# A change to a kernel

A Trainium2 kernel in Tile. Each change is traced through the code before it is run; then its result is given, and at the end why.

## The inputs

From the reference program:

~~~python
D_MODEL = 1024
BATCH = 1
SEQ = 1024
DEPTH = 1
GRID_W = 64
CTX_LEN = 256
N_HEADS = 8
HEAD_DIM = 64
ATTN_W = N_HEADS * HEAD_DIM
WIN_ROWS_MAX = 8
WIN_COLS = 16
FOURIER_GROUPS = 4
FOURIER_GROUP_DIM = 64
FOURIER_W = FOURIER_GROUPS * FOURIER_GROUP_DIM
CONV_W = 256
CONV_K = 31
N_BRANCHES = 3
NORM_EPS = 1e-6
IN_SIZES = (ATTN_W,) * 4 + (FOURIER_W,) * 2 + (CONV_W,) * 3 + (D_MODEL,) * N_BRANCHES
IN_W = sum(IN_SIZES)
kernel_name = 'hybrid_natten_fourier_conformer_prefix_block'
_drawn_inputs = setup_inputs
def setup_inputs(seed: int = 0) -> dict:
    key = jax.random.key(seed)
    ks = jax.random.split(key, 20)
    def nrm(k, shape, s):
        return jax.random.normal(k, shape, jnp.float32) * s
    return {
        'x': nrm(ks[0], (BATCH, SEQ, D_MODEL), 1.0),
        'c': nrm(ks[1], (BATCH, D_MODEL), 1.0),
        'ctx': nrm(ks[2], (BATCH, CTX_LEN, D_MODEL), 1.0),
        'c_ctx': nrm(ks[3], (D_MODEL,), 1.0),
        'w_mod': nrm(ks[4], (DEPTH, D_MODEL, 3 * D_MODEL), 0.5 * D_MODEL ** -0.5),
        'b_mod': nrm(ks[5], (DEPTH, 3 * D_MODEL), 0.01),
        'g_pre': 1.0 + nrm(ks[6], (DEPTH, D_MODEL), 0.02),
        'g_post': 1.0 + nrm(ks[7], (DEPTH, D_MODEL), 0.02),
        'w_in': nrm(ks[8], (DEPTH, D_MODEL, IN_W), D_MODEL ** -0.5),
        'rpb': nrm(ks[9], (DEPTH, N_HEADS, 2 * WIN_ROWS_MAX - 1, 2 * WIN_COLS - 1), 0.5),
        'w_four': nrm(ks[10], (DEPTH, FOURIER_W, FOURIER_W), FOURIER_W ** -0.5),
        'conv_dw': nrm(ks[11], (DEPTH, CONV_K, CONV_W), CONV_K ** -0.5),
        'conv_db': nrm(ks[12], (DEPTH, CONV_W), 0.01),
        'conv_ln_g': 1.0 + nrm(ks[13], (DEPTH, CONV_W), 0.02),
        'conv_ln_b': nrm(ks[14], (DEPTH, CONV_W), 0.01),
        'w_pw': nrm(ks[15], (DEPTH, CONV_W, CONV_W), CONV_W ** -0.5),
        'p_attn': nrm(ks[16], (DEPTH, ATTN_W, D_MODEL), ATTN_W ** -0.5),
        'p_four': nrm(ks[17], (DEPTH, FOURIER_W, D_MODEL), FOURIER_W ** -0.5),
        'p_conv': nrm(ks[18], (DEPTH, CONV_W, D_MODEL), CONV_W ** -0.5),
        'w_out': nrm(ks[19], (DEPTH, D_MODEL, D_MODEL), D_MODEL ** -0.5),
    }
def setup_inputs(seed=0):
    import zlib
    import numpy as np
    out = dict(_drawn_inputs(seed))
    spreads = {}
    factors = {'b_mod': 5.172,
     'g_pre': 6.523,
     'g_post': 25.982,
     'rpb': 5.323,
     'conv_db': 50.985,
     'conv_ln_g': 39.654,
     'conv_ln_b': 64.0}
    for name, (base, spread) in spreads.items():
        noise = np.random.default_rng([zlib.crc32(name.encode()), seed]).standard_normal(out[name].shape)
        drawn = base * np.exp(spread * noise) if base else spread * noise
        out[name] = jnp.asarray(drawn.astype(out[name].dtype))
    for name, factor in factors.items():
        out[name] = (out[name] * factor).astype(out[name].dtype)
    return out
~~~

## The kernel

This version passes the check below. Parts that the changes do not touch are left out, as marked.

~~~python
import math
from contextlib import ExitStack
import numpy as np
import concourse.bass as bass
import concourse.tile as tile
from concourse import mybir
from concourse._compat import with_exitstack
from concourse.masks import make_identity
F32 = mybir.dt.float32
F32R = mybir.dt.float32r
BF16 = mybir.dt.bfloat16
AF = mybir.ActivationFunctionType
ALU = mybir.AluOpType
PSUM = bass.MemoryType.PSUM
DRAM = bass.MemoryType.DRAM
P = 128
D = 1024
T = 1024
TC = 256
KT = D // P
EPS = 1e-6
NEG = -1.0e30
GW = 64
ROWS = T // GW
CONV_K = 31
PADL = CONV_K // 2
RPB_R0 = 5
RPB_ROWS = 26
RPB_PITCH = 32
Q0, K0, V0, GA0, UF0, GF0, CA0, CB0, GC0, SA0, SF0, SC0 = (
    0, 512, 1024, 1536, 2048, 2304, 2560, 2816, 3072, 3328, 4352, 5376,
)
COL_BSH, COL_BSC, COL_GPRE, COL_C, COL_DB, COL_LG, COL_LB, COL_DW = 0, 8, 16, 24, 32, 34, 36, 38
NCOL = COL_DW + 2 * CONV_K
def dap(ap, offset, dims):
    return bass.AP(tensor=ap.tensor, offset=ap.offset + offset, ap=dims)
def f32(ap):
    return ap.bitcast(F32)
@with_exitstack
def block_kernel(ctx: ExitStack, tc: tile.TileContext, x, ctxt, cvec, cctx, wmodt, wgate,
                 rows2, cols, w_in, rpbp, w_four, w_pw, pst, w_out, masks, bdc, bds, dcos, dsin, out):
    nc = tc.nc
    pe, act, dve, pool, sp = nc.tensor, nc.scalar, nc.vector, nc.gpsimd, nc.sync
    def after(later, earlier):
        tc.add_manual_dep(later.ins, earlier.ins.name,
                          mybir.DependencyInfo(mybir.DependencyClass.NoSync, mybir.DependencyReason.DATA),
                          reason="issue order")
    def pools(stack, **kw):
        return stack.enter_context(tc.tile_pool(reuse_waits="tile", **kw))
    dpool = ctx.enter_context(tc.tile_pool(name="dpool", bufs=1, space=DRAM))
    vd = dpool.tile([T + TC, D], F32, name="vd")
    fcd = dpool.tile([8, P, T], F32, name="fcd")
    thd = dpool.tile([16, P, T], F32, name="thd")
    rsd = dpool.tile([1, T], F32, name="rsd")
    wsd = dpool.tile([8, P, 1024], F32, name="wsd")
    cst = ctx.enter_context(tc.tile_pool(name="cst", bufs=1))
    wp = ctx.enter_context(tc.tile_pool(name="wp", bufs=2))
    hstack = ctx.enter_context(ExitStack())
    hp = pools(hstack, name="hp", bufs=1)
    colt = cst.tile([P, NCOL], F32, name="colt")
    sp.dma_start(colt, cols)
    ident = cst.tile([P, P], F32, name="ident")
    make_identity(nc, ident)
    mhalf = cst.tile([P, 1], F32, name="mhalf")
    pool.memset(mhalf, -0.5)
    ones = cst.tile([P, P], F32, name="ones")
    pool.memset(ones, 1.0)
    hb = cst.tile([P, 4], F32, name="hb")
# ... lines 69 to 75 stand in the diff
    held = []
    state = {"raw": 0, "spl": 0}
    def wreq(ap, k, n, parts=1, lo=None):
        wq.append([ap, k, n, None, None, None, parts, lo])
        return len(wq) - 1
    def emit_raw(i):
        while state["raw"] <= min(i, len(wq) - 1):
            e = wq[state["raw"]]
            t = wp.tile([P, e[1], e[2]], F32, tag="raw", bufs=2, name=f"raw{state['raw']}")
            sp.dma_start(t, e[0])
            e[3] = t
            state["raw"] += 1
    def emit_split(i):
        while state["spl"] <= min(i, len(wq) - 1):
            j = state["spl"]
            emit_raw(j)
            e = wq[j]
# ... lines 93 to 103 stand in the diff
                for op, prev in zip(ops, held):
                    after(op, prev)
            state["spl"] += 1
    def wget(i):
        emit_split(i)
        emit_raw(i + 1)
        emit_split(i + 1)
        emit_raw(i + 2)
        return wq[i][4], wq[i][5]
    def wcol(c0, parts=1):
        return wreq(w_in[:, c0:c0 + P].rearrange("(k p) c -> p k c", p=P), KT, P, parts)
    def mm3(ps, wh, wl, mh, ml, start, stop, **kw):
        pe.matmul(ps, wh, mh, start=start, stop=False, **kw)
        pe.matmul(ps, wh, ml, start=False, stop=False, **kw)
        pe.matmul(ps, wl, mh, start=False, stop=stop, **kw)
    def tokens_half(pm, wh, wl, half):
        ps = pm.tile([P, 512], F32, tag="m", name="ps")
        s = slice(half * 512, half * 512 + 512)
        for k in range(KT):
            mm3(ps, wh[:, k], wl[:, k], hh[k][:, s], hl[k][:, s], k == 0, k == KT - 1)
            if k % 2 == 1 and k < KT - 1:
                yield None
        yield ps
    def run(gen):
        ps = None
        for v in gen:
            if v is not None:
                ps = v
        return ps
    def wv(ch, kk):
        return wreq(w_in[kk * 512:(kk + 1) * 512, V0 + ch * 256:V0 + ch * 256 + 256]
                    .rearrange("(k p) c -> p k c", p=P), 4, 256, 2)
    def wdft(m, ch):
        return wreq(m[:, ch * 256:(ch + 1) * 256].rearrange("(k p) c -> p k c", p=P), 4, 256, 2)
    i_s = [[0, 0, 0] for _ in range(8)]
    i_v, i_kc, i_dft = [[0, 0], [0, 0]], [0] * 4, [[0, 0], [0, 0]]
    i_uf = [wcol(UF0 + c * P, 4) for c in range(2)]
    i_cb1 = wcol(CB0 + P)
    for n in range(2):
        for i in range(2):
            i_v[n][i] = wv(n, i)
            i_kc[2 * n + i] = wcol(K0 + (2 * n + i) * P)
    for n in range(4):
        i_dft[n // 2][n % 2] = wdft((dcos, dsin)[n % 2], n // 2)
        if n < 3:
            i_s[n][1] = wcol(SF0 + n * P, 2)
    i_k, i_q, i_ga = [0] * 4, [0] * 4, [0] * 4
    i_k[0], i_q[0] = wcol(K0), wcol(Q0)
    i_s[3][1] = wcol(SF0 + 3 * P)
    i_k[1] = wcol(K0 + P)
    i_p = [0] * 8
    plan = [["s0", "s1", "q1", "s2"], ["k2", "g0", "q2", "s3"], ["k3", "g1", "q3", "s4"],
            ["g2", "s5", "g3", "s6"]]
    for what in sum(plan, []) + ["s7"]:
        n = int(what[1])
        if what[0] == "k":
            i_k[n] = wcol(K0 + n * P)
        elif what[0] == "q":
            i_q[n] = wcol(Q0 + n * P)
        elif what[0] == "g":
            i_ga[n] = wcol(GA0 + n * P)
        else:
            i_s[n][2] = wcol(SC0 + n * P)
    i_f = [wcol(SF0 + d * P) for d in (4, 5)]
    pairs = []
# ... lines 169 to 188 stand in the diff
    pz = pools(stm, name="pz", bufs=2)
    pst0 = pools(st, name="pst0", bufs=2, space=PSUM)
    ps0 = pools(st, name="ps0", bufs=1, space=PSUM)
    sman = ExitStack()
    sman.enter_context(tc.manual_schedule(engines={
        mybir.EngineType.PE, mybir.EngineType.Activation, mybir.EngineType.DVE, mybir.EngineType.Pool,
        mybir.EngineType.SP}))
    H = (slice(0, 512), slice(512, 1024))
    def wide(tag, name):
        return wp.tile([P, KT, P], F32, tag=tag, name=name).rearrange("p k c -> p (k c)")
    def row_load(src, tag):
        r = wide("wlo", f"sr_{tag}")[0:1]
        sp.dma_start(r, src)
        return r, p0.tile([P, D], F32, name=f"sb_{tag}")
    def row_act(b, h, ps):
        act.activation(b[:, H[h]], ps, AF.Tanh, scale=0.5)
    def row_end(b, h, ps):
        dve.scalar_tensor_tensor(out=b[:, H[h]], in0=b[:, H[h]], scalar=1.0, in1=ps, op0=ALU.add, op1=ALU.mult)
    def row_half(r, b, h):
        ps = pst0.tile([P, 512], F32, tag="tp", name="ps")
        pe.matmul(ps, ones[0:1, :], r[:, H[h]], start=True, stop=True)
        row_act(b, h, ps)
        row_end(b, h, ps)
    wts = {}
    def load_mod(kt):
        wts[kt] = []
        for s in range(2):
            if kt < 5:
                t = pz.tile([P, D], F32, tag="wmod", name="wt", bufs=NB)
            else:
                t = p0.tile([P, D], F32, tag=f"x{2 * (kt - 5) + s}", name="wt")
            sp.dma_start(t, wmodt[s * D + kt * P:s * D + (kt + 1) * P, :])
            wts[kt].append(t)
    def modulation(kt, row, av, sv, which=(0, 1)):
        m = pz.tile([P, 1], F32, tag="mm", name="m")
        for s in which:
            jk = pz.tile([P, D], F32, tag="junk", name="jk", bufs=1)
            dve.tensor_tensor_reduce(out=jk, in0=wts[kt][s], in1=row, scale=0.5,
                                     scalar=colt[:, 8 * s + kt:8 * s + kt + 1],
                                     op0=ALU.mult, op1=ALU.add, accum_out=m if s else sv[:, kt:kt + 1])
        if 1 in which:
            dve.scalar_tensor_tensor(out=av[:, kt:kt + 1], in0=m, scalar=1.0,
                                     in1=colt[:, COL_GPRE + kt:COL_GPRE + kt + 1], op0=ALU.add, op1=ALU.mult)
    def norm_load(src, i, pl):
        xt = pl.tile([P, D], F32, tag=f"x{i}", name=f"x{i}")
        sp.dma_start(xt, src[i * P:(i + 1) * P, :])
        return xt
    def norm_scale(xt, pl, jp, jtag, eng=None):
        jk = jp.tile([P, D], F32, tag=jtag, name="sq", bufs=1)
        ms = pl.tile([P, 1], F32, tag="ms", name="ms", bufs=3)
        if eng is dve:
            dve.tensor_tensor_reduce(out=jk, in0=xt, in1=xt, scale=1.0 / D, scalar=EPS, op0=ALU.mult,
                                     op1=ALU.add, accum_out=ms)
        else:
            ss = pl.tile([P, 1], F32, tag="ss", name="ss", bufs=3)
            act.activation(jk, xt, AF.Square, accum_out=ss)
            dve.tensor_scalar(out=ms, in0=ss, scalar1=1.0 / D, scalar2=EPS, op0=ALU.mult, op1=ALU.add)
        rs = pl.tile([P, 1], F32, tag="rs", name="rs", bufs=3)
        pool.tensor_tensor(out=rs, in0=ms, in1=mhalf, op=ALU.pow)
        return lambda: dve.tensor_scalar(out=xt, in0=xt, scalar1=rs, scalar2=None, op0=ALU.mult)
    av = cst.tile([P, KT], F32, name="av")
# ... lines 250 to 254 left out
    c_ps = [[ps0.tile([P, 512], F32, name=f"c{c}_{h}") for h in range(2)] for c in range(3)]
    def w0_load(k):
        w0[k] = [pz.tile([P, 384], F32, tag="w0r", name="wr", bufs=3)]
        sp.dma_start(w0[k][0], w_in[k * P:(k + 1) * P, CA0:CA0 + 384])
    def w0_split(k):
        w0[k] += [pz.tile([P, 384], F32R, tag=f"w0{x}", name=f"w0{x}", bufs=3) for x in "hl"]
        split(*w0[k])
    xT = {}
    def turn(k, h):
# ... lines 264 to 266 left out
        if h == 0:
            if k < 6:
                xT[k] = wide(("raw", "whi", "wlo")[k // 2], f"xT{k}")
# ... lines 270 to 273 left out
        act.copy(xT[k][:, H[h]], tp)
    h32s = {}
    def h_mod(k, h, eng):
        t = h32s[k, h] = pz.tile([P, 512], F32, tag="h32", name="h32", bufs=3)
        src = xT[k][:, H[h]]
# ... lines 279 to 283 left out
    def h_split(k, h, eng=None):
        split(h32s.pop((k, h)), hh[k][:, H[h]], hl[k][:, H[h]], eng)
# ... lines 286 to 288 left out
    def c_part(k, h):
        _, wh, wl = w0[k]
        for lo in range(2):
            for c in range(3):
                cs = slice(c * P, (c + 1) * P)
                if lo:
                    pe.matmul(c_ps[c][h], wh[:, cs], hl[k][:, H[h]], start=False, stop=k == KT - 1)
                else:
                    pe.matmul(c_ps[c][h], wh[:, cs], hh[k][:, H[h]], start=k == 0, stop=False)
                    pe.matmul(c_ps[c][h], wl[:, cs], hh[k][:, H[h]], start=False, stop=False)
# ... lines 299 to 313 left out
    for h in range(2):
        pe.matmul(c_ps[1 + h][1], ones[0:1, :], xrow[0][:, H[h]], start=True, stop=True)
# ... lines 316 to 377 left out
    for k in range(2, KT):
# ... lines 379 to 384 left out
        if k == 4:
            emit_raw(1)
        if k == KT - 1:
            emit_split(0)
# ... lines 389 to 403 left out
    u = [cv.tile([P, T + CONV_K - 1], F32, name=f"u{c}") for c in range(2)]
    cacc = [cva.tile([P, T], F32, name=f"cacc{c}") for c in range(2)]
    for c in range(2):
        pool.memset(u[c][:, 0:PADL], 0.0)
        pool.memset(u[c][:, PADL + T:], 0.0)
# ... lines 409 to 415 left out
    def conv_gen(c):
        for k in range(CONV_K):
            w = dwt[:, c * CONV_K + k:c * CONV_K + k + 1]
            if k == 0:
                dve.tensor_scalar(out=cacc[c], in0=u[c][:, 0:T], scalar1=w,
                                  scalar2=colt[:, COL_DB + c:COL_DB + c + 1], op0=ALU.mult, op1=ALU.add)
            else:
                tc.keep_in_program_order(dve.scalar_tensor_tensor(
                    out=cacc[c], in0=u[c][:, k:k + T], scalar=w, in1=cacc[c], op0=ALU.mult, op1=ALU.add))
# ... lines 425 to 435 left out
    def taps(n):
        for _ in range(n):
# ... lines 438 to 447 left out
    yf = [hcp.tile([P, T], F32, name=f"yf{m}") for m in range(2)]
    fa = pools(bx, name="fa", bufs=1)
    uts = [fa.tile([P, T], F32, tag=f"fold{c}", name=f"ut{c}") for c in range(2)]
# ... lines 451 to 455 left out
    def defer(n, f):
        if now[0] is None:
            f()
        else:
            later.append((now[0] + n, f))
# ... lines 461 to 467 left out
    def gate_tile(wi, pmx, tmp, pre, post):
        wh, wl = wget(wi)
        for h in range(2):
            for ps in tokens_half(pmx, wh, wl, h):
# ... lines 472 to 481 left out
    def col_tile(wi, use):
        wh, wl = wget(wi)
        for h in range(2):
            for v in tokens_half(pm, wh, wl, h):
# ... lines 486 to 488 left out
    def value_part(ch, wi, tiles):
        wh, wl = wget(i_v[ch][wi])
        for t in range(10):
            for kk in range(4):
# ... lines 493 to 497 left out
                mm3(tiles[t // 2][:, t % 2], lh, ll, wh[:, kk], wl[:, kk], k == 0 and t % 2 == 0,
                    k == KT - 1, skip_group_check=True)
            yield
            if wi == 1 and t % 2 == 1:
                for i in range(2):
# ... lines 503 to 506 left out
                    sp.dma_start(vd[(t - 1 + i) * P:(t + i) * P, ch * 512:(ch + 1) * 512],
                                 f32(vs.rearrange("p a b c -> p (a b c)")))
    def context_keys(p):
        wh, wl = wget(i_kc[p])
        ps = pm.tile([P, 256], F32, tag="m", name="ps")
        for k in range(KT):
            mm3(ps, wh[:, k], wl[:, k], ch_[k], cl_[k], k == 0, k == KT - 1)
# ... lines 514 to 517 left out
    def dft_part(ch, i, eo):
        wh, wl = wget(i_dft[ch][i])
        eo.append(pm.tile([P, 2, 256], F32, tag="m", name="eo"))
        for m in range(2):
            ms = slice(m * P, (m + 1) * P)
            for k in range(4):
                mm3(eo[i][:, m], ae[i][0][:, k, ms], ae[i][1][:, k, ms], wh[:, k], wl[:, k], k == 0, k == 3)
# ... lines 525 to 527 left out
        for m in range(2):
# ... lines 529 to 534 left out
            if ch == 0:
                dve.tensor_tensor(out=yf[m][:, T - 1:T - 256:-1], in0=es[:, 1:], in1=pso[:, 1:], op=ALU.add)
            else:
                dve.tensor_tensor(out=yf[m][:, T - 256:T - 512:-1], in0=es, in1=pso, op=ALU.add)
                pool.tensor_copy(yf[m][:, 512:513], edge[m][:, 1:2])
    def put_th(row):
        def use(h, v):
            th = gt.tile([P, 512], F32, tag="gth", name="th")
            act.activation(th, v, AF.Tanh, scale=0.5)
            sp.dma_start(thd[row][:, h * 512:h * 512 + 512], th)
        return use
    hb2 = {}
    def main_b():
# ... lines 548 to 550 left out
        for ch in range(2):
            tiles = [pm.tile([P, 2, 256], F32, tag="m", name="ps") for _ in range(5)]
# ... lines 553 to 561 left out
        for m in range(2):
            sp.dma_start(fcd[4 + m], yf[m])
    main = main_b()
    tap = {"rate": 0.0, "acc": 0.0}
    def adv(n):
        for _ in range(n):
# ... lines 568 to 579 left out
    for k in range(KT):
# ... lines 581 to 586 left out
        split(h32, ch_[k], cl_[k])
# ... lines 588 to 593 left out
    def half_load(src, shape, tag, bp, b2, rtag=None):
        r = b2.tile(shape, F32, tag=rtag or f"cr{tag}", name=f"r_{tag}", bufs=2 if rtag else 1)
        sp.dma_start(r, src)
        hi = bp.tile(shape, F32R, name=f"h_{tag}")
        lo = bp.tile(shape, F32R, name=f"l_{tag}")
        split(r, hi, lo)
        return hi, lo
# ... lines 601 to 603 left out
    ef, of, alt = [], [], []
    def fold(c):
# ... lines 606 to 608 left out
        rev = ut[:, T - 1:512:-1]
# ... lines 610 to 615 left out
        split(e32, eh, el)
        split(o32, oh, ol)
        ef.append((eh, el))
        of.append((oh, ol))
    def fold_alt(c):
# ... lines 621 to 624 left out
        dve.tensor_tensor(out=df, in0=ut[:, 0:T:2], in1=ut[:, 1:T:2], op=ALU.subtract)
        dve.tensor_reduce(out=a32[:, 1:2], in_=df, axis=mybir.AxisListType.X, op=ALU.add)
        ah, al = bp.tile([P, 2], F32R, name=f"ah{c}"), bp.tile([P, 2], F32R, name=f"al{c}")
        split(a32, ah, al)
        alt.append((ah, al))
# ... lines 630 to 634 left out
    for si, (bh_, bl_) in enumerate(((bch, bcl), (bsh, bsl))):
        for k in range(2):
# ... lines 637 to 639 left out
            lo = fa.tile([P, 256], F32R, name=f"wcl{si}{k}")
            split(ps, hi, lo, dve)
            wch[si][k] = (hi, lo)
            adv(2)
    ae = []
    for si, (f, nm) in enumerate(((ef, "a"), (of, "b"))):
        fh = fa.tile([P, 4, 256], F32R, tag="fold0" if si else "foldbh", name=f"{nm}h")
        fl = fa.tile([P, 4, 256], F32R, tag="fold1" if si else "foldbl", name=f"{nm}l")
        for n in range(4):
# ... lines 649 to 652 left out
            split(ps, fh[:, n], fl[:, n], dve)
# ... lines 654 to 656 left out
        ae.append((fh, fl))
    edge = []
    for m in range(2):
# ... lines 660 to 666 left out
        edge.append(ed)
        adv(2)
    for _ in main:
# ... lines 670 to 691 left out
    def bias_base(p, a, h_, ty):
        t = a1.tile([P, 12, 32], F32, tag=f"braw{h_}{ty}", name="braw")
        off = (2 * p + h_) * RPB_ROWS * RPB_PITCH + (RPB_R0 - 4 * a) * RPB_PITCH - 8 * ty
        sp.dma_start(t.rearrange("p a b -> p (a b)"),
# ... lines 696 to 701 left out
    def k_tile(p):
        kst = a1.tile([P, 2, T], F32R, tag="kst", name="kst", bufs=2)
        wh, wl = wget(i_k[p])
        for h in range(2):
            for v in tokens_half(pm, wh, wl, h):
# ... lines 707 to 710 left out
    def q_tile(p):
        wh, wl = wget(i_q[p])
        for h in range(2):
            qd = a1.tile([P, 2, 2, 4, P], F32R, tag="qd", name="qd", bufs=3)
            for v in tokens_half(pm, wh, wl, h):
# ... lines 716 to 731 left out
            kv[p][1].append(qd)
        vc = a1.tile([P, 2, 256], F32R, tag="vc", name="vc", bufs=2)
        sp.dma_start(f32(vc), vd[T:T + TC, p * 256:(p + 1) * 256].rearrange("(b p) e -> p b e", p=P))
# ... lines 735 to 752 left out
    yc = [bp.tile([P, T], F32, name=f"yc{m}") for m in range(2)]
    vs8 = bp.tile([P, 8], F32, name="vs8")
    halves = [slice(h * 512, h * 512 + 512) for h in range(2)]
    def split_ln(src):
        hi = b2.tile([P, 512], F32R, tag="lnh", name="hi", bufs=4)
        lo = b2.tile([P, 512], F32R, tag="lnl", name="lo", bufs=4)
        split(src, hi, lo)
        return hi, lo
    cs = [[split_ln(cacc[c][:, s]) for c in range(2)] for s in halves]
    sqs = [[], []]
    for h, s in enumerate(halves):
# ... lines 764 to 768 left out
        for c in range(2):
# ... lines 770 to 772 left out
            sqs[h].append(split_ln(t))
# ... lines 774 to 784 left out
    sp.dma_start(rsd.rearrange("o (t p) -> p (o t)", p=P), rs8)
    rsb = bp.tile([P, T], F32, name="rsb")
    sp.dma_start(rsb, dap(rsd[0:1, 0:1], 0, [[0, P], [1, T]]))
    adv(7)
    zz = []
    for h, s in enumerate(halves):
        zz.append([])
        for c in range(2):
# ... lines 793 to 799 left out
            zz[h].append(split_ln(z))
    for h, s in enumerate(halves):
        adv(4)
        for m in range(2):
# ... lines 804 to 808 left out
            if h == 1:
                sp.dma_start(fcd[6 + m], yc[m])
    for _ in main:
# ... lines 812 to 816 left out
    attn = [aop.tile([P, T], F32, tag="attn", name="attn0", bufs=2)]
    a2 = pools(ats, name="a2", bufs=2)
    def s_tile(d):
        wh, wl = wget(i_s[d][2])
        for h in range(2):
            for v in tokens_half(pm, wh, wl, h):
                if v is not None:
                    th = a2.tile([P, 512], F32, tag="gth", name="th")
                    act.activation(th, v, AF.Tanh, scale=0.5)
                    sp.dma_start(thd[d][:, h * 512:h * 512 + 512], th)
                yield
    th3 = []
    def ga_tile(p):
        if p == 3:
            wh, wl = wget(i_ga[p])
            for h in range(2):
                for ps in tokens_half(pm, wh, wl, h):
# ... lines 834 to 839 left out
                th3.append(th)
# ... lines 841 to 843 left out
        sp.dma_start(fcd[p], attn[p])
    FILL = {"k": k_tile, "q": q_tile, "s": s_tile, "g": ga_tile}
    live = {}
# ... lines 847 to 854 left out
    def scores(p, a, j, h_):
# ... lines 856 to 858 left out
        r0 = 4 * a
        if h_ == 0:
            vt = a2.tile([P, 3, 256], F32R, tag="vt", name="vt", bufs=2)
            for g in range(3):
                sp.dma_start(f32(vt[0:4 * W, g]),
                             dap(vd[0:1, 0:1], ((r0 + 4 * g) * GW + C) * D + p * 256,
# ... lines 865 to 869 left out
        mov = kst[:, h_].rearrange("p (r c) -> p r c", c=GW)[:, r0:r0 + 12, C:C + W]
# ... lines 871 to 901 left out
    def turn(p, a, j, h_):
        n, kw = 12 * WJ[j], 4 * WJ[j]
        pr, _ = live.pop(("pr", p, a, j, h_))
# ... lines 905 to 917 left out
    def weighted(p, a, j, h_):
        vc = kv[p][2]
        kw = 4 * WJ[j]
        vt, (pt, _) = live["vt", p, a, j], live.pop(("pt", p, a, j, h_))
# ... lines 922 to 954 left out
    for i in range(NU + 4):
        n = i % 16
        if n == 0:
            for _ in cur:
                pass
            if i < NU:
                cur, left = fill_pair(i // 16), 8 * len(plan[i // 16])
                if i > 0:
                    attn.append(aop.tile([P, T], F32, tag="attn", name=f"attn{i // 16}", bufs=2))
# ... lines 964 to 982 left out
        for _ in range(share):
# ... lines 984 to 989 left out
    sp.dma_start(fcd[3], attn[3])
# ... lines 991 to 997 left out
    mgt = [mp.tile([P, 4, T], F32, name=f"mg{i}") for i in range(2)]
    mg = [mgt[d // 4][:, d % 4] for d in range(8)]
    ds = ExitStack()
    gp = pools(ds, name="gp", bufs=1)
    pm = pools(ds, name="pmd", bufs=8, space=PSUM)
    d2s = ExitStack()
    d2 = pools(d2s, name="d2", bufs=5)
    def tmp(name):
        return d2.tile([P, 512], F32, tag="tmp", name=name)
    def slot(i, name):
        return gp.tile([P, T], F32R, tag=f"g{i}", name=name)
    tsum = {n: [slot(4 * i + j, f"t{n}{j}") for j in range(4)] for i, n in enumerate((2, 3, 4))}
    bop = {(1, 1): [(hh[k][:, H[0]], hl[k][:, H[0]]) for k in range(4)],
           (2, 1): [(hh[4 + k][:, H[0]], hl[4 + k][:, H[0]]) for k in range(4)],
           (2, 2): [(hh[4 + k][:, H[1]], hl[4 + k][:, H[1]]) for k in range(4)],
           1: [(hh[k][:, H[1]], hl[k][:, H[1]]) for k in range(4)]}
    for n in (2, 3, 4):
        bop[n] = [(tsum[n][k // 2][:, H[k % 2]], tsum[n][2 + k // 2][:, H[k % 2]]) for k in range(4)]
    MG = (6, 5, 4, 7, 3, 2, 1, 0)
    ts = {}
    def parts(k):
        return [[f32(v) for v in bop[i][k]] for i in ((1, 1), 1, (2, 1), (2, 2))]
    def h_sums(k):
        (b11, l11), (b12, l12), _, (b22, l22) = parts(k)
        for n in (1, 2, 3, 0):
            i = 4 * k + (n - 1) % 4
            ts[n, k] = mg[MG[i // 2]][:, H[i % 2]]
        t0, t1, t2, t3 = (ts[n, k] for n in range(4))
        dve.tensor_tensor(out=t0, in0=b12, in1=l12, op=ALU.add)
        pool.tensor_tensor(out=t2, in0=b22, in1=l22, op=ALU.add)
        dve.tensor_tensor(out=t1, in0=t0, in1=b11, op=ALU.subtract)
        dve.tensor_tensor(out=t1, in0=t1, in1=l11, op=ALU.subtract)
        pool.tensor_tensor(out=t3, in0=t2, in1=t0, op=ALU.subtract)
        dve.tensor_tensor(out=t2, in0=t2, in1=t1, op=ALU.subtract)
    def h_last(k):
        b21, l21 = parts(k)[2]
        t2 = ts[4, k] = ts[2, k]
        pool.tensor_tensor(out=t2, in0=b21, in1=t2, op=ALU.subtract)
        pool.tensor_tensor(out=t2, in0=t2, in1=l21, op=ALU.add)
    def h_split(n, *ks):
        for k in ks:
            split(ts[n, k], *bop[n][k], pool if n == 4 else dve)
    ops = {}
    NP = len(pairs)
    def wtile(nm):
        return [wp.tile([P, KT, P], F32R, tag=t, name=nm) for t in ("whi", "wlo")]
    def put(n, name, src, hl_, j):
        dst = [v[:, 4 * j:4 * j + 4] for v in hl_]
        split(src, *dst, dve)
        ops[n, name] = dst
    def blocks(n):
        if n >= NP:
            c0, c1 = ((n - NP + 4 * i) * P for i in range(2))
            return (mgt[0][:, :, c0:c0 + P], mgt[1][:, :, c0:c0 + P],
                    mgt[0][:, :, c1:c1 + P], mgt[1][:, :, c1:c1 + P])
        r0, r1 = (wq[i][3] for i in pairs[n][2])
        return r0[:, 0:4], r0[:, 4:8], r1[:, 0:4], r1[:, 4:8]
    def prep_a(n):
        if n < NP:
            emit_raw(pairs[n][2][1])
        a11, a12, _, _ = blocks(n)
        c0 = wtile(f"c0{n}")
        put(n, "a11", a11, c0, 0)
        put(n, "a12", a12, c0, 1)
    def wsum(n, i):
        a11, a12, a21, a22 = blocks(n)
        i0, i1, op = ((a21, a22, ALU.add), (ops.get((n, 0)), a11, ALU.subtract), (a11, a21, ALU.subtract),
# ... lines 1065 to 1071 stand in the diff
        put(n, "s1", ops[n, 0], c1, 0)
        put(n, "s2", ops[n, 1], c1, 1)
    def prep_c(n):
        c2 = wtile(f"c2{n}")
        put(n, "s3", ops[n, 2], c2, 0)
        put(n, "s4", ops[n, 3], c2, 1)
    def prep_d(n):
        c3 = (slot(14, f"c3{n}") if n < NP else hp.tile([P, T], F32R, tag="hh7", name=f"c3{n}"))
        c3 = c3.rearrange("p (k c) -> p k c", k=8)
        c3 = c3[:, 0:4], c3[:, 4:8]
        put(n, "a22", blocks(n)[3], c3, 0)
        if n < NP:
            emit_raw(pairs[n][2][1] + 2)
    def product(ps, n, a, b, start):
        ah, al = ops[n, a]
        for k in range(4):
            mm3(ps, ah[:, k], al[:, k], *(bop if n < NP else wop)[b][k], start and k == 0, k == 3, skip_group_check=True)
    def bank(name):
        return pm.tile([P, 512], F32, tag="m", name=name)
    def snap(n, ps, eng, name):
        t = tmp(name) if n < NP else d3.tile([P, 512], F32, name=name, **(dict(tag="tmp", bufs=2) if name == "s5" else dict(tag="c")))
        if eng is act:
            act.copy(t, ps)
        else:
            dve.tensor_copy(t, ps)
        return t
    def emit_th(row, h, src):
        th = d2.tile([P, 512], F32, tag="th", name="th", bufs=2)
        act.activation(th, src, AF.Tanh, scale=0.5)
        sp.dma_start(row[:, H[h]], th)
    def emit_gate(n, i, h, src):
        if n >= NP:
            emit_out(n, i, h, src)
            return
        kind, d, _ = pairs[n]
        s = H[h]
        if kind == "a":
            act.activation(mg[d + i][:, s], src, AF.Tanh, scale=0.5)
        elif kind == "s":
            emit_th(thd[d + i], h, src)
        else:
            th = d2.tile([P, 512], F32, tag="th", name="th", bufs=2)
            act.activation(th, src, AF.Tanh, scale=0.5)
            dve.scalar_tensor_tensor(out=th, in0=th, scalar=1.0, in1=src, op0=ALU.add, op1=ALU.mult)
            pool.tensor_tensor(out=mg[d + i][:, s], in0=mg[d + i][:, s], in1=th, op=ALU.mult)
            sp.dma_start(fcd[d + i][:, s], mg[d + i][:, s])
    def add(n, eng, a, b, name):
        t = tmp(name) if n < NP else a
        eng.tensor_tensor(out=t, in0=a, in1=b, op=ALU.add)
        return t
    px = {}
    def step(n, what):
        if what == "p1":
            px[n, "x"] = bank("x")
            product(px[n, "x"], n, "a11", (1, 1), True)
            px[n, "s1"] = snap(n, px[n, "x"], act, "s1")
        elif what == "p2":
            y = bank("y")
            product(y, n, "a12", (2, 1), True)
            emit_gate(n, 0, 0, add(n, dve, px[n, "s1"], y, "c11"))
        elif what == "p5":
            px[n, "z"] = bank("z")
# ... lines 1134 to 1155 left out
    state["lo"] = dve
    wf = [wget(w) for w in i_f]
    del state["lo"]
# ... lines 1159 to 1182 left out
    prep_c(0)
# ... lines 1184 to 1188 left out
    def stack_load():
        for k in range(8):
            for t, s in zip((hh, hl), H):
                sp.dma_start(f32(t[k][:, H[0]]), fcd[k][:, s])
    def stack_in(*ks):
        for k in ks:
            gh.append(slot(order[2 * k], f"gh{k}"))
            gl.append(slot(order[2 * k + 1], f"gl{k}"))
        for t, s in zip((hh, hl), H):
            for k in ks:
                split(f32(t[k][:, H[0]]), gh[k][:, s], gl[k][:, s], dve)
    def go(n, *what):
        for w in what:
            step(n, w)
    prep_d(0)
    go(0, "p1")
    h_split(3, 2, 3)
    go(0, "p2", "p5")
    h_split(4, 0, 1)
    go(0, "p6")
# ... lines 1209 to 1212 left out
    for r in range(4, 8):
        sp.dma_start(mg[r], fcd[r])
    go(0, "p3")
    go(1, "p1")
    prep_b(1)
    wsum(1, 2)
    wsum(1, 3)
    go(0, "p7", "g7")
    go(1, "p2")
    prep_c(1)
    go(0, "p4")
    prep_d(1)
    for n in range(1, NP):
        more = n + 1 < NP
        if n > 1:
            go(n, "p1", "p2")
        if not more:
            stack_load()
        go(n, "p6")
        if more:
            prep_a(n + 1)
            wsum(n + 1, 0)
            wsum(n + 1, 1)
        else:
            stack_in(0, 1)
            state["lo"] = dve
            emit_split(i_p[0])
        go(n, "p5")
        go(n, "p7")
        if more:
            go(n, "g7")
            prep_b(n + 1)
            wsum(n + 1, 2)
            wsum(n + 1, 3)
        else:
            stack_in(2, 3)
            go(n, "g7")
        go(n, "p3")
        if more:
            prep_c(n + 1)
        else:
            stack_in(4)
        go(n, "p4")
        if more:
            prep_d(n + 1)
    stack_in(5, 6, 7)
    hslot = [f"h{c}{k}" for k in range(KT) for c in "hl"]
    def hw(i, name):
        return hp.tile([P, T], F32, tag=hslot[i], name=name)
    wr = {}
    def load_blocks():
        for b in range(4):
            for j in range(2):
                wr[b, j] = hw(2 * b + j, f"wr{b}{j}")
                r0 = (b // 2) * 512 + j * 256
                sp.dma_start(wr[b, j].rearrange("p (k c) -> p k c", k=2),
                             w_out[r0:r0 + 256, (b % 2) * 512:(b % 2) * 512 + 512].rearrange("(k p) c -> p k c", p=P))
    def wt(n, j, eng):
        i0, i1 = ((1, 0), (3, 4), (3, 1), (2, 5))[n]
        wr[4 + n, j] = hw(8 + 2 * n + j if n < 2 else (2 + j if n == 2 else 12 + j), f"wt{n}{j}") \
            if n != 2 else wr[1, j]
        eng.tensor_tensor(out=wr[4 + n, j], in0=wr[i0, j], in1=wr[i1, j], op=ALU.subtract)
# ... lines 1275 to 1291 stand in the diff
    gate = {}
    gws, grow = {}, []
    def gw_load(k):
        if k < 8:
            t = gws[k] = hw((12, 13, 15)[k % 3], "gw")
            sp.dma_start(t, wgate[k * P:(k + 1) * P, :])
    def gate_rows(k):
        if k == 0:
            act.activation(cth, colt[:, COL_C:COL_C + KT], AF.Tanh, scale=0.5)
            dve.scalar_tensor_tensor(out=csil, in0=cth, scalar=1.0, in1=colt[:, COL_C:COL_C + KT],
                                     op0=ALU.add, op1=ALU.mult)
            dve.tensor_scalar(out=gacc, in0=gws[0], scalar1=csil[:, 0:1], scalar2=None, op0=ALU.mult)
        else:
            dve.scalar_tensor_tensor(out=gacc, in0=gws[k], scalar=csil[:, k:k + 1], in1=gacc,
                                     op0=ALU.mult, op1=ALU.add)
            gw_load(k + 2)
    def grow_load():
        for i in range(2):
            grow.append(hw(12 + i, "grow"))
            sp.dma_start(grow[i], dap(rows2, i * D, [[0, P], [1, D]]))
    def gate_end():
        ggb = gate["ggb"] = hw(15, "ggb")
        for s in H:
            ps = bank("ps")
            pe.matmul(ps, ones, gacc[:, s], start=True, stop=True)
            dve.scalar_tensor_tensor(out=ggb[:, s], in0=ps, scalar=0.5, in1=grow[0][:, s], op0=ALU.mult, op1=ALU.add)
            pool.tensor_tensor(out=ggb[:, s], in0=ggb[:, s], in1=grow[1][:, s], op=ALU.mult)
    thq = {}
    def th_load(d):
        for h in range(2):
            for b in (1, 2):
                t = thq[d, b, h] = tmp("th") if b == 1 else swp.tile([P, 512], F32, tag="sw", name="th")
                sp.dma_start(t, thd[d + 8 * (b == 1)][:, H[h]])
    def project(d):
        wh, wl = wget(i_p[d])
        for h in range(2):
            s = H[h]
            thq[d, 0, h] = mg[d][:, s]
            for b, (k0, k1) in enumerate(((0, 4), (4, 6), (6, 8))):
                ps = bank("ps")
                for k in range(k0, k1):
                    mm3(ps, wh[:, k], wl[:, k], gh[k][:, s], gl[k][:, s], k == k0, k == k1 - 1)
                t = thq[d, b, h]
                dve.scalar_tensor_tensor(out=t, in0=t, scalar=1.0, in1=ps, op0=ALU.add, op1=ALU.mult)
                if b > 0:
                    eng = dve if d == 7 and h == 1 else pool
                    eng.tensor_tensor(out=mg[d][:, s], in0=mg[d][:, s], in1=t, op=ALU.add)
            side(d, h)
    def side(d, h):
        if h == 0 and d < 7:
            th_load(d + 1)
        if (d, h) in GR:
            for k in GR[d, h]:
                gate_rows(k)
        if d == 1:
            wt(0, h, dve)
        elif d == 2:
            wt(1, h, dve)
            wt(2, h, pool)
            if h == 0:
                wstore(0)
        elif d == 3:
            wt(3, h, dve)
            if h == 0:
                wstore(1)
                wstore(2)
        elif d == 4 and h == 0:
            wstore(3)
        elif d == 5 and h == 0:
# ... lines 1361 to 1378 stand in the diff
        gw_load(k)
# ... lines 1380 to 1385 stand in the diff
    yrow = {}
    xts = {}
    def x_load(n):
        for i in range(2):
            t = xts[n, i] = wp.tile([P, D], F32, tag="raw", name="xt", bufs=2)
            r = (n - NP + 4 * i) * P
            sp.dma_start(t, x[r:r + P, :])
    def emit_out(n, i, h, src):
        t = n - NP + 4 * i
        ggb = gate["ggb"]
        sq = d3.tile([P, 512], F32, tag="tmp", name="sq", bufs=2)
        act.activation(sq, src, AF.Square, accum_out=ssum[:, 2 * t + h:2 * t + h + 1])
        if (i, h) == (1, 0):
            y = d3.tile([P, 512], F32, tag="c", name="y")
            dve.tensor_tensor(out=y, in0=src, in1=ggb[:, H[h]], op=ALU.mult)
        else:
            y = src
            pool.tensor_tensor(out=y, in0=y, in1=ggb[:, H[h]], op=ALU.mult)
        yrow[t, h] = y
        if (t, 1 - h) not in yrow:
            return
        v = d3.tile([P, 1], F32, tag="v", name="v", bufs=2)
        dve.tensor_tensor(out=v, in0=ssum[:, 2 * t:2 * t + 1], in1=ssum[:, 2 * t + 1:2 * t + 2], op=ALU.add)
        dve.tensor_scalar(out=v, in0=v, scalar1=1.0 / D, scalar2=16.0 * EPS, op0=ALU.mult, op1=ALU.add)
        rs = d3.tile([P, 1], F32, tag="rs", name="rs", bufs=2)
        pool.tensor_tensor(out=rs, in0=v, in1=mhalf, op=ALU.pow)
        xt = xts[n, i]
        for hh_ in (1 - h, h):
            s = H[hh_]
            dve.scalar_tensor_tensor(out=xt[:, s], in0=yrow[t, hh_], scalar=rs, in1=xt[:, s], op0=ALU.mult, op1=ALU.add)
            sp.dma_start(out[t * P:(t + 1) * P, s], xt[:, s])
    n = NP
    a12 = mgt[1][:, :, 0:P]
    dst = [v[:, 4:8] for v in ops["c0"]]
    for ks in (slice(0, 3), slice(3, 4)):
        split(a12[:, ks], *(v[:, ks] for v in dst), dve)
    ops[n, "a12"] = dst
# ... lines 1423 to 1444 stand in the diff
    wsum(n + 1, 0)
    wsum(n + 1, 1)
    go(n, "p3")
    prep_b(n + 1)
    wsum(n + 1, 2)
    wsum(n + 1, 3)
    prep_c(n + 1)
    go(n, "p4")
    prep_d(n + 1)
    for n in range(NP + 1, NP + 4):
        more = n + 1 < NP + 4
        x_load(n)
        go(n, "p1", "p2")
        go(n, "p6")
        if more:
            prep_a(n + 1)
            wsum(n + 1, 0)
            wsum(n + 1, 1)
        go(n, "p5")
        go(n, "p7")
        go(n, "g7")
        if more:
            prep_b(n + 1)
            wsum(n + 1, 2)
            wsum(n + 1, 3)
        go(n, "p3")
        if more:
            prep_c(n + 1)
        go(n, "p4")
        if more:
            prep_d(n + 1)
    allman.close()
    ds.close()
    ms_.close()
    hstack.close()
def _masks():
    m = np.full((P, 6, 384), NEG, np.float32)
    for a in range(2):
        for jt, (j, W, C) in enumerate(((0, 24, 0), (1, 32, 8), (3, 24, 40))):
            v = m[:, a * 3 + jt, :12 * W].reshape(8, 16, 12, W)
            for r in range(8):
                rs = min(max(8 * a + r - 4, 0), ROWS - 8) - 4 * a
                for c in range(16):
                    cs = min(max(16 * j + c - 8, 0), GW - 16) - C
                    v[7 - r, 15 - c, rs:rs + 8, cs:cs + 16] = 0.0
    return m
def _constants():
    n = np.arange(512)
    ph = 2.0 * np.pi * ((n[:, None] * n[None, :]) % 1024) / 1024.0
    d = np.arange(64)
    pd = 2.0 * np.pi * ((d[:, None] * d[None, :]) % 64) / 64.0
    bc, bs = np.zeros((P, P)), np.zeros((P, P))
    for i in range(2):
        s = slice(64 * i, 64 * i + 64)
        bc[s, s], bs[s, s] = np.cos(pd) / 256.0, np.sin(pd) / 256.0
    return [a.astype(np.float32) for a in (bc, bs, np.cos(ph), np.sin(ph))]
def kernel(**inputs):
    import concourse.bacc as bacc
    from concourse.bass_utils import run_bass_kernel_spmd
    g = {k: np.asarray(v) for k, v in inputs.items()}
    def col(v, n):
        return v.reshape(n, P).T
# ... lines 1507 to 1511 left out
    arrays = {
        "x": g["x"][0], "ctx": g["ctx"][0], "c": g["c"], "c_ctx": g["c_ctx"][None],
        "wmodt": wm[:, :2 * D].T, "wgate": wm[:, 2 * D:],
        "rows2": np.stack([bm[2 * D:], g["g_post"][0]])[None],
        "cols": np.concatenate([col(bm[:D], 8), col(bm[D:2 * D], 8), col(g["g_pre"][0], 8), col(g["c"][0], 8),
                                col(g["conv_db"][0], 2), col(g["conv_ln_g"][0], 2), col(g["conv_ln_b"][0], 2),
                                dw[:, :P].T, dw[:, P:].T], axis=1),
        "w_in": g["w_in"][0], "rpbp": rpbp, "w_four": g["w_four"][0], "w_pw": g["w_pw"][0],
        "pst": np.concatenate([g["p_attn"][0], g["p_four"][0], g["p_conv"][0]]),
        "w_out": g["w_out"][0], "masks": _masks(), "bdc": bc, "bds": bs, "dcos": dc, "dsin": dsn,
# ... lines 1522 to 1524 left out
    for name, a in arrays.items():
        a = np.ascontiguousarray(a)
        feed[f"in_{name}_dram"] = a
        aps.append(nc.dram_tensor(f"in_{name}_dram", a.shape, mybir.dt.from_np(a.dtype), kind="ExternalInput").ap())
    o = nc.dram_tensor("out_0_dram", (T, D), F32, kind="ExternalOutput").ap()
# ... lines 1530 to 1532 left out
    return r.results[0]["out_0_dram"].reshape(1, T, D)
~~~

## The check

Each version is built for the chip and then run in the instruction-level simulator with its race detector on. The run must end, and the outputs must be finite and agree with the reference within bounds. A version can fail by a data race, a semaphore race, a deadlock, NaN or inf, wrong values, a read of memory that it has not written, or a refusal by the build. The simulator fills memory that was never written with NaN and refuses most reads of bytes that still belong to an earlier tile. Tile gives a tile its slot at its first write; tiles of one tag take their slots in the order in which the code first writes them, while other ready work may be reordered; a deadlock over slots is found when the kernel is built.

## Change 1, to the kernel above

~~~diff
--- before.py
+++ after.py
@@ -69,7 +69,6 @@
     dve.tensor_scalar(out=hb, in0=colt[:, COL_LG:COL_LG + 4], scalar1=0.5, scalar2=None, op0=ALU.mult)
     hh = [hp.tile([P, T], F32R, tag=f"hh{k}", name=f"hh{k}") for k in range(KT)]
     hl = [hp.tile([P, T], F32R, tag=f"hl{k}", name=f"hl{k}") for k in range(KT)]
-    WB = (0, 2, 4, 5, 6, 3, 7)
     def split(src, hi, lo, lo_eng=None):
         return act.copy(hi, src), (lo_eng or pool).tensor_tensor(out=lo, in0=src, in1=f32(hi), op=ALU.subtract)
     wq = []
@@ -93,11 +92,8 @@
             if e[6] == 0:
                 state["spl"] += 1
                 continue
-            if len(e) > 8:
-                e[4], e[5] = e[8]()
-            else:
-                e[4] = wp.tile([P, e[1], e[2]], F32R, tag="whi", name=f"whi{j}")
-                e[5] = wp.tile([P, e[1], e[2]], F32R, tag="wlo", name=f"wlo{j}")
+            e[4] = wp.tile([P, e[1], e[2]], F32R, tag="whi", name=f"whi{j}")
+            e[5] = wp.tile([P, e[1], e[2]], F32R, tag="wlo", name=f"wlo{j}")
             for i in range(e[6]):
                 ks = slice(i * e[1] // e[6], (i + 1) * e[1] // e[6])
                 ops = split(e[3][:, ks], e[4][:, ks], e[5][:, ks], e[7] or state.get("lo"))
@@ -169,20 +165,8 @@
     for kind, d, c0 in ([("s", 14, SF0 + 6 * P), ("g", 6, GC0), ("g", 4, GF0)]
                         + [("a", d, SA0 + d * P) for d in range(0, 8, 2)]):
         pairs.append((kind, d, [wcol(c0 + i * P, 0) for i in range(2)]))
-    i_w = []
-    def wblock(i):
-        b, j = WB[i // 2], i % 2
-        ap = (w_out[(b // 2) * 512 + j * 256:(b // 2) * 512 + j * 256 + 256, (b % 2) * 512:(b % 2) * 512 + 512]
-              .rearrange("(k p) c -> p k c", p=P) if b < 4 else
-              wsd[2 * (b - 4) + j].rearrange("p (k c) -> p k c", k=2))
-        i_w.append(wreq(ap, 2, 512))
-        wq[-1].append(lambda: wdst(i))
     for d in range(8):
         i_p[d] = wreq(pst[:, d * P:(d + 1) * P].rearrange("(k p) c -> p k c", p=P), KT, P)
-        for _ in range(2 if d in (4, 5, 6) else 0):
-            wblock(len(i_w))
-    for i in range(6, 14):
-        wblock(i)
     st = ExitStack()
     stm = ExitStack()
     p0 = pools(stm, name="p0", bufs=1)
@@ -1065,7 +1049,7 @@
                       (a12, ops.get((n, 1)), ALU.subtract))[i]
         t = swp.tile([P, 512], F32, tag="sw", name=f"w{i}")
         t = t.rearrange("p (k c) -> p k c", k=4)
-        (pool if n % NP else dve).tensor_tensor(out=t, in0=i0, in1=i1, op=op)
+        (pool if n else dve).tensor_tensor(out=t, in0=i0, in1=i1, op=op)
         ops[n, i] = t
     def prep_b(n):
         c1 = [slot(12 + i, f"c1{n}").rearrange("p (k c) -> p k c", k=8) for i in range(2)]
@@ -1275,17 +1259,27 @@
     def wstore(n):
         for j in range(2):
             sp.dma_start(wsd[2 * n + j], wr[4 + n, j])
-    def wdst(i):
-        tags = (hslot[2 * i:2 * i + 2] if i < 7 else None)
-        if tags:
-            v = [hp.tile([P, T], F32R, tag=t, name=f"wo{i}") for t in tags]
-        else:
-            v = [slot((0, 1, 2, 3, 4, 5, 6, 7, 8, 9, 10, 11, 14, 15)[2 * (i - 7) + c], f"wo{i}") for c in range(2)]
-        v = [t.rearrange("p (k c) -> p k c", k=2) for t in v]
-        wop.setdefault(WK[i // 2], []).extend((v[0][:, k], v[1][:, k]) for k in range(2))
-        return v
-    wop = {}
+    WB = (0, 2, 4, 5, 6, 3, 7)
     WK = ((1, 1), (2, 1), 1, 2, 3, (2, 2), 4)
+    WD = ((6, 7), (2, 3), (0, 1), (10, 11), (4, 5), (12, 13), (8, 9),
+          (8, 9), (6, 7), (10, 11), (14, 15), (0, 1), (2, 3), (4, 5))
+    WL = {8: 0, 9: 1, 10: 2, 11: 3, 12: 4}
+    wop = {k: [None] * 4 for k in WK}
+    wld = {}
+    def wload(i):
+        b, j = WB[i // 2], i % 2
+        r0 = (b // 2) * 512 + j * 256
+        t = wld[i] = (gp.tile([P, T], F32, tag=f"g{WL[i]}", name=f"wl{i}") if i in WL else
+                      wp.tile([P, T], F32, tag="raw", name=f"wl{i}", bufs=2))
+        sp.dma_start(t.rearrange("p (k c) -> p k c", k=2),
+                     w_out[r0:r0 + 256, (b % 2) * 512:(b % 2) * 512 + 512].rearrange("(k p) c -> p k c", p=P)
+                     if b < 4 else wsd[2 * (b - 4) + j].rearrange("p (k c) -> p k c", k=2))
+    def wsplit(i, lo=None):
+        b, j = WB[i // 2], i % 2
+        v = [hp.tile([P, T], F32R, tag=hslot[t], name=f"wo{i}") if i < 7 else slot(t, f"wo{i}") for t in WD[i]]
+        split(wld[i] if i in wld else wr[b, j], *v, lo or dve)
+        for k in range(2):
+            wop[WK[i // 2]][2 * j + k] = tuple(t[:, H[k]] for t in v)
     csil = cst.tile([P, KT], F32, name="csil")
     cth = cst.tile([P, KT], F32, name="cth")
     gacc = hw(14, "gacc")
@@ -1361,18 +1355,15 @@
             grow_load()
         elif d == 6 and h == 0:
             gate_end()
-        if d in (4, 5, 6):
-            if h == 0:
-                emit_split(i_w[2 * (d - 4) + 1])
-                emit_raw(i_p[d + 1] + 1)
-            else:
-                emit_split(i_p[d + 1])
+        for i in WS.get((d, h), ()):
+            wsplit(i)
         if d == 7 and h == 0:
-            emit_split(i_w[6])
-            emit_raw(i_w[8])
+            wload(6)
+            wload(7)
             c0 = wtile("c0o")
             put(NP, "a11", mgt[0][:, :, 0:P], c0, 0)
             ops["c0"] = c0
+    WS = {(4, 0): (0,), (4, 1): (1,), (5, 0): (2,), (5, 1): (3,), (6, 0): (4,), (6, 1): (5,)}
     GR = {(0, 1): (0, 1), (1, 0): (2, 3), (1, 1): (4,), (2, 0): (5,), (2, 1): (6, 7)}
     th_load(0)
     for k in range(3):
@@ -1380,6 +1371,8 @@
     load_blocks()
     for d in range(8):
         project(d)
+    for i in range(8, 13):
+        wload(i)
     d2s.close()
     d3 = pools(ds, name="d3", bufs=4)
     ssum = cst.tile([P, 16], F32, name="ssum")
@@ -1423,22 +1416,24 @@
     wsum(n, 0)
     wsum(n, 1)
     go(n, "p1")
+    wsplit(6)
     prep_b(n)
-    emit_split(i_w[7])
-    go(n, "p2")
+    wload(13)
     wsum(n, 2)
     wsum(n, 3)
-    emit_split(i_w[8])
+    go(n, "p2")
+    wsplit(7)
+    wsplit(8)
+    prep_c(n)
     go(n, "p5")
-    prep_c(n)
-    emit_split(i_w[9])
-    emit_split(i_w[10])
+    wsplit(9)
     go(n, "p6")
-    emit_split(i_w[11])
+    wsplit(10)
+    wsplit(11)
     prep_d(n)
     go(n, "p7")
-    emit_split(i_w[12])
-    emit_split(i_w[13])
+    wsplit(12)
+    wsplit(13)
     x_load(n)
     go(n, "g7")
     prep_a(n + 1)
~~~

### Trace

1. The hunks, in order.
 - `WB` leaves the top; `emit_split` loses the `e[8]` branch, so every entry that it splits takes `whi`/`wlo`.
 - `wblock` and `i_w` go; `wq` now ends with the contiguous `i_p[0..7]`.
 - `wsum`: `n % NP` becomes `n`, so the `n == NP` sums move from `dve` to `pool`.
 - `wdst` is replaced by `WB, WD, WL, wload, wsplit`, with `wop` as lists of four. Tags: `raw`, `g0..g15`, `hslot`.
 - `side`: splits 0..5 come from `WS`; (7,0) now loads blocks 6 and 7 into `raw`.
 - After the projections, `wload(8..12)` fills g0..g4.
 - The `n = NP` sequence is reordered.

2. Weight ring. Does `project` still get its weights without the removed `emit_split(i_p[d + 1])`? `wget(i_p[d])` splits i_p[d+1] and loads i_p[d+2]. At d=0 that gives split 1, raw 2. At d=4: split 5, raw 6. At d=6: split 7, and the next load is bounded by `len(wq) - 1`. At d=7 nothing is added. Splitting d+1 needs the `whi` slot of d-1, whose matmuls are already written. The removed calls only stepped over the interleaved entries, which no longer exist.

3. Raw ring, two slots. wl6 and wl7 at (7,0) follow i_p[6] and i_p[7]; i_p[7] was split inside `wget(i_p[6])`, so both slots come free. `wload(13)` is third and needs wl6 read: `wsplit(6)` stands before it. `x_load(NP)` takes two more, needing wl7 and wl13 read: `wsplit(7)` and `wsplit(13)` both precede it. No tile of the ring waits on a reader written later.

4. The hp tags. `hslot[2k]` is hhk and `hslot[2k+1]` is hlk. `load_blocks` puts wr[0..3] in 0..7; `wt` puts wr[4] in 8,9, wr[5] in 10,11, wr[6] in place in 2,3 and wr[7] in 12,13. Each split is tried against the last reader of its destination.
 - i=0 (4,0): reads slot 0, writes 6,7 = wr[3]. Last readers are `wt(1)` and `wt(2)` at d=2.
 - i=1 (4,1): reads 1, writes 2,3 = wr[6]. `wstore(2)` at (3,0) is the last reader.
 - i=2 (5,0): block 2, reads 4, writes 0,1, read last by i=0 and i=1.
 - i=3 (5,1): reads 5, writes 10,11 = wr[5]. `wt(3)` read it at d=3, `wstore(1)` at (3,0).
 - i=4 (6,0): block 4, reads 8, writes 4,5, whose readers were i=2, i=3 and `wt(3)`.
 - i=5 (6,1): reads 9, writes 12,13. `grow` lives there and `gate_end` reads it at (6,0), earlier. wr[7] left those slots after `wstore(3)` at (4,0).
 - i=6: reads raw, writes 8,9, freed by i=4 and i=5.
 Slots 14 (`gacc`, then c3) and 15 (`ggb`) are not in `WD` for i<7.

5. Is any direct source already overwritten? wr[1,j] is changed in place by `wt(2)`, but block 1 is not in `WB`. Block 3, whose tile i=0 destroys, is reloaded from `w_out` by `wload(10)` and `wload(11)`. Block 6 comes back from `wsd[4]` and `wsd[5]`, blocks 5 and 7 from `wsd[2..3]` and `wsd[6..7]`; every `wstore` is written by (4,0), well before (7,0). The stores and loads go through the tile `wsd`, so their dependency is tracked and does not rest on the SP queue's order. That matters, because the Trainium skill's DMA page says that two DMAs of one queue are not ordered by it and that a dependent one must wait on the first's completion.

6. The gp tags. wl8..wl12 in g0..g4 replace gh/gl tiles, whose last readers are the matmuls of `project(7)`, written before. Then:
 - i=7 writes 8,9; i=8 reads g0 and writes 6,7; i=9 reads g1 and writes 10,11.
 - i=10 reads g2, writes 14,15.
 - i=11 reads g3, writes 0,1: wl8 and wl9 were read by i=8 and i=9.
 - i=12 reads g4, writes 2,3: wl10 and wl11 are done.
 - i=13 reads raw, writes 4,5: wl12 is done.
 `prep_b` keeps 12,13, and c3 at `n >= NP` lies in hh7. No split overlaps its own source and no two live tiles share a tag. Both dtypes are four bytes at [P, T], so the slots do not grow.

7. Contents of `wop`. WK pairs (1,1) with block 0, (2,1) with 2, 1 with 4, 2 with 5, 3 with 6, (2,2) with 3, 4 with 7. Entry `2 * j + k` holds rows j*256 + k*128, and `H[k]` selects 512 columns of the "(k c)" layout that `load_blocks` and `wload` both write. First is i=0: entries 0,1 of (1,1). Last is i=13: entries 2,3 of key 4. All 28 entries get filled. In `wload` the conditional spans the whole source argument, so b<4 reads `w_out` and the rest read `wsd`.

8. Is a key read before it is filled? `p1` uses (1,1), filled at d=4; `p2` uses (2,1), filled at d=5. The bodies of p5, p6, p7, p3 and p4 are left out. With sums s1..s4 and differences B12-B11, B22-T1, B22-B12, B21-T2 the products form the seven-product scheme: p5 key 1 (i=4,5), p6 key 2 (i=6,7), p7 key 3 (i=8,9), p3 (2,2) (i=10,11), p4 key 4 (i=12,13). New availability is through 8 at p5, 9 at p6, 11 at p7 and 13 at p3, which suffices. An unfilled key would be `None` at build time, so this pairing carries the inference.

9. Left operands in the new order. `prep_b` follows `wsum` 0 and 1; sums 2 and 3 follow `prep_b`; `prep_c` follows them. The `sw` ring sees the same order of first writes, 0,1,2,3. `prep_c` before `p5` takes the `whi` slot of i_p[7], whose products are finished. `prep_a(n + 1)` takes that of c0o, used by p1 and p2.

10. Engine legality. `wsum` on `pool` reads `mgt` and `sw`, both SBUF, and so stays clear of the rule that GpSimd cannot touch PSUM. `wsplit` uses an `act` copy and a `dve` subtract on SBUF, the same pair as `split` elsewhere. Pool's new sums stand before the `emit_out` multiply of p2 and need nothing from it, so no cycle forms.

11. Names. `WS` is assigned before `project` runs, and `side` looks it up at the call. No printed line still uses `i_w` or `wdst`. Both `wsplit` and `product` find `wop` already bound.

12. Weighing. No fault is found. The riskiest new accesses are `wsplit(11)` to `wsplit(13)`, written over staging tiles g0..g4; the order of `wsplit(8)` through `wsplit(12)` reads each staged tile first. What remains is the unseen step bodies. The forecast is that the version passes.

Verdict before the run: it passes the check (chance of passing: 90 in 100).

### Result

The version passed the check.

## Why change 1 passed

A near version deadlocked:

~~~text
DeadlockException: Deadlock detected!
Tile wo4_8671 (needed by I-8673, InstTensorTensor from kernel.py::73) is waiting for a slot of tag 'hl2' of pool 'hp' (bufs=1); all of that tag's slots are held by wr21_8138.
Tile wo3_8795 (needed by I-8797, InstTensorCopy from kernel.py::73) is waiting for a slot of tag 'hh6' of pool 'hp' (bufs=1); all of that tag's slots are held by grow_8630.
Tile wl7_8801 (needed by I-8802, InstDMACopy from kernel.py::1274) is waiting for a slot of tag 'raw' of pool 'wp' (bufs=2); all of that tag's slots are held by raw62_8588, wl6_8799.
[cut]
~~~

From that version to this one:

~~~diff
--- before.py
+++ after.py
@@ -1262,5 +1262,5 @@
     WB = (0, 2, 4, 5, 6, 3, 7)
     WK = ((1, 1), (2, 1), 1, 2, 3, (2, 2), 4)
-    WD = ((6, 7), (2, 3), (0, 1), (12, 13), (4, 5), (10, 11), (8, 9),
+    WD = ((6, 7), (2, 3), (0, 1), (10, 11), (4, 5), (12, 13), (8, 9),
           (8, 9), (6, 7), (10, 11), (14, 15), (0, 1), (2, 3), (4, 5))
     WL = {8: 0, 9: 1, 10: 2, 11: 3, 12: 4}
@@ -1364,5 +1364,5 @@
             put(NP, "a11", mgt[0][:, :, 0:P], c0, 0)
             ops["c0"] = c0
-    WS = {(4, 0): (0,), (4, 1): (1,), (5, 0): (2,), (5, 1): (4,), (6, 0): (5,), (7, 0): (3,)}
+    WS = {(4, 0): (0,), (4, 1): (1,), (5, 0): (2,), (5, 1): (3,), (6, 0): (4,), (6, 1): (5,)}
     GR = {(0, 1): (0, 1), (1, 0): (2, 3), (1, 1): (4,), (2, 0): (5,), (2, 1): (6, 7)}
     th_load(0)
~~~

The tightest place is a one-slot `hp` tag reused while its old block still has readers. `wsplit(4)` writes `WD[4] = (4, 5)`, that is `hh2` and `hl2`, where `load_blocks` put `wr[2, 0]` and `wr[2, 1]`. The last reader of `wr[2, 1]` is `wsplit(3)`. The entry `(5, 1): (3,), (6, 0): (4,)` puts that reader first.

In the near version `WS` ran 4 at (5, 1) and 3 only at (7, 0). The message shows exactly this: `wo4_8671` waits for `hl2`, held by `wr21_8138`, whose remaining reader had yet to come. `I-8673` is the subtract of `split`, on `dve`. Under the manual schedule the `dve` reads of `grow` in `gate_end` at (6, 0) likely stood behind it, so `wo3_8795`, then aimed at slot 12 (`hh6`), found `grow_8630` still there.

The `WD` swap goes with the new order. Entry 3 now runs at (5, 1), before `gate_end`, so it takes 10, 11, last used by `wt(3)` and `wstore(1)`. Entry 5 runs at (6, 1), after `gate_end`, and takes 12, 13.

The deciding rule, from the task's slot statement and the message: with `bufs=1`, every reader of the old tile must be able to run before the new tile's first write.

On a chip. No chip run of this version is shown, and a pass in the simulator leaves that open.

The trace in hindsight. The forecast was right. Step 4 decided it: it names i=2, i=3 and `wt(3)` as readers of slots 4,5, and puts i=5 after `gate_end`. Step 1 is false in "loads blocks 6 and 7 into `raw`": `wload(6)` and `wload(7)` take entries 6 and 7, and `WB[3] = 5`, so both are halves of block 5. Step 8 rested on left-out bodies of p5, p6, p7, p3 and p4, inferred from the seven-product scheme. The pass settles that every key was filled before its read, and that no slot cycle remains.

To carry over. When in-place reuse of one-slot tags is rescheduled, list for each new tile every reader of the tile it displaces, and check that each is written earlier and is not queued behind the new write on an engine held to program order.
